# A change to a kernel

A Trainium2 kernel in raw Bass. Each change is traced through the code before it is run; then its result is given, and at the end why.

## The inputs

From the reference program:

~~~python
D_MODEL = 1024
BATCH = 1
SEQ = 256
DEPTH = 1
DEC_BATCH = 8
DEC_SEQ = 1
PAST_LEN = 2048
PAGE_SIZE = 128
CONV_DIM = D_MODEL
CONV_W = 3
HEAD_DIM = 64
N_HEADS = D_MODEL // HEAD_DIM
N_KV = max(N_HEADS // 8, 1)
GROUP = N_HEADS // N_KV
WINDOW = 128
ATTN_BLOCK = 128
ATTN_SCALE = HEAD_DIM ** -0.5
N_BUCKETS = 32
MAX_DISTANCE = 128
NEG_INF = -1e30
N_EXPERTS = 32
TOP_K = 4
D_EXPERT = D_MODEL
SWIGLU_ALPHA = 1.702
SWIGLU_LIMIT = 7.0
MOE_BLOCK = 128
EPS = 1e-5
IN_SPLITS = (CONV_DIM, CONV_DIM, CONV_DIM, N_HEADS * HEAD_DIM, N_KV * HEAD_DIM, N_KV * HEAD_DIM, D_MODEL, D_MODEL)
IN_DIM = sum(IN_SPLITS)
kernel_name = 'hybrid_shortconv_swa_moe_step'
_drawn_inputs = setup_inputs
def setup_inputs(seed: int = 0) -> dict:
    key = jax.random.key(seed)
    ks = jax.random.split(key, 24)
    def nrm(k, shape, s):
        return jax.random.normal(k, shape, jnp.float32) * s
    win_buf = min(WINDOW, PAST_LEN)
    return {
        'x_prompt': nrm(ks[0], (BATCH, SEQ, D_MODEL), 1.0),
        'x_sample': nrm(ks[1], (DEC_BATCH, DEC_SEQ, D_MODEL), 1.0),
        'state_conv': nrm(ks[2], (DEPTH, DEC_BATCH, CONV_W - 1, CONV_DIM), 1.0),
        'cache_k_win': nrm(ks[3], (DEPTH, DEC_BATCH, win_buf, N_KV, HEAD_DIM), 1.0),
        'cache_v_win': nrm(ks[4], (DEPTH, DEC_BATCH, win_buf, N_KV, HEAD_DIM), 1.0),
        'rel_bias': nrm(ks[5], (N_BUCKETS, N_HEADS), 0.5),
        'attn_norm_w': 1.0 + nrm(ks[6], (DEPTH, D_MODEL), 0.01),
        'w_in': nrm(ks[7], (DEPTH, D_MODEL, IN_DIM), D_MODEL ** -0.5),
        'conv_w': nrm(ks[8], (DEPTH, CONV_W, CONV_DIM), CONV_W ** -0.5),
        'q_norm_w': 1.0 + nrm(ks[9], (DEPTH, HEAD_DIM), 0.01),
        'k_norm_w': 1.0 + nrm(ks[10], (DEPTH, HEAD_DIM), 0.01),
        'sinks': nrm(ks[11], (DEPTH, N_HEADS), 0.5),
        'w_out': nrm(ks[12], (DEPTH, D_MODEL, D_MODEL), D_MODEL ** -0.5),
        'ffn_norm_w': 1.0 + nrm(ks[13], (DEPTH, D_MODEL), 0.01),
        'w_router': nrm(ks[14], (DEPTH, D_MODEL, N_EXPERTS), D_MODEL ** -0.5),
        'b_router': nrm(ks[15], (DEPTH, N_EXPERTS), 0.01),
        'w_up': nrm(ks[16], (DEPTH, N_EXPERTS, D_MODEL, 2 * D_EXPERT), D_MODEL ** -0.5),
        'b_up': nrm(ks[17], (DEPTH, N_EXPERTS, 2 * D_EXPERT), 0.01),
        'w_down': nrm(ks[18], (DEPTH, N_EXPERTS, D_EXPERT, D_MODEL), D_EXPERT ** -0.5),
        'b_down': nrm(ks[19], (DEPTH, N_EXPERTS, D_MODEL), 0.01),
    }
def setup_inputs(seed=0):
    import zlib
    import numpy as np
    out = dict(_drawn_inputs(seed))
    spreads = {}
    factors = {'q_norm_w': 8.0,
     'k_norm_w': 4.485,
     'sinks': 41.36,
     'b_up': 8.0,
     'b_down': 8.0,
     'b_router': 2.928}
    for name, (base, spread) in spreads.items():
        noise = np.random.default_rng([zlib.crc32(name.encode()), seed]).standard_normal(out[name].shape)
        drawn = base * np.exp(spread * noise) if base else spread * noise
        out[name] = __import__('jax').numpy.asarray(drawn.astype(out[name].dtype))
    for name, factor in factors.items():
        out[name] = (out[name] * factor).astype(out[name].dtype)
    return out
~~~

## The kernel

This version passes the check below. Parts that the changes do not touch are left out, as marked.

~~~python
from contextlib import ExitStack
import numpy as np
import concourse.bass as bass
from concourse import mybir
from concourse.alu_op_type import AluOpType as ALU
F32 = mybir.dt.float32
BF16 = mybir.dt.bfloat16
I32 = mybir.dt.int32
ACT = mybir.ActivationFunctionType
AX = mybir.AxisListType
D = 1024
SEQ, DEC = 256, 8
NT = SEQ + DEC
KT = D // 128
HD, NKV, GROUP = 64, 2, 8
NH = NKV * GROUP
WIN = 128
REV = 4 * WIN + 1
NBUCKET, MAXDIST = 32, 128
NE, TOPK = 32, 4
FF = 1024
EPS = 1e-5
NEG = -1e30
ALPHA, LIMIT = 1.702, 7.0
TOK = [(0, 128), (128, 128), (256, DEC)]
CAP = 64
PASSES = -(-NT // CAP)
PAIRS = NE // 2
SLOTS = 6
SLOT = 4096
W_IN_CHUNKS, W_OUT_CHUNKS = 13, 2
FIRST_CHUNKS = W_IN_CHUNKS + W_OUT_CHUNKS
ROWS = 4
UP_CHUNKS, DOWN_CHUNKS = 4, 2
PAIR_CHUNKS = UP_CHUNKS + DOWN_CHUNKS
SINGLE = {10: 0, 11: 1}
FIRST_PLACE = {0: 0, 1: 1, 2: 2, 3: 3, 4: 4, 5: 5, 6: 6, 7: 7, 8: 0, 9: 1}
FIRST_ORDER = [0, 1, 11, 2, 3, 10, 7, "8a", 4, "6a", 5, "6b", "refill"]
AHEAD = 7
FIRST_PIECES = [1, 1, 1, 1, 1, 1, 2, 2, 3, 3, 1, 1]
MOVED_BEFORE = {9: 1, 12: 2, 13: 3}
HALF_FREED = FIRST_CHUNKS + 1
FREED = {j: HALF_FREED + n + 1 for n, j in enumerate(FIRST_PLACE)}
UNIT = [1, 2, 3, 0]
UNITS_KEPT = len(UNIT)
ODD, EVEN = 0, -PAIR_CHUNKS
assert 2 * PAIR_CHUNKS % UNITS_KEPT == 0
PAIRS2_TURNS = 2 * PAIR_CHUNKS // UNITS_KEPT
# ... lines 49 to 56 stand in the diff
def filled(c):
    return sum(32 * (n > 0) for n in range(c + 1) if place(n) == place(c))
def before(c, what="w"):
    r = RING.index((what, c)) - SLOTS
    return RING[r][1] + 1 if r >= 0 else 0
def slot(c, s):
    return 100 * c + s
XIN, BG, CG, QC, KC_, VC_, GC, GA = 0, 1024, 2048, 3072, 4096, 4224, 4352, 5376
C_ID, C_IOTA, C_SEL, C_BLK, C_TRI, C_ONE, C_BUCKET, C_N = 0, 128, 193, 227, 355, 483, 611, 739
V_ANORM, V_FNORM, V_CONV, V_QN, V_KN, V_N = 0, 8, 16, 40, 41, 42
def constants():
    c = np.zeros((128, C_N), np.float32)
    p = np.arange(128)
    c[:, C_ID:C_ID + 128] = np.eye(128)
    c[:, C_BLK:C_BLK + 128] = (p[:, None] // HD) == (p[None, :] // HD)
    c[:, C_TRI:C_TRI + 128] = p[:, None] < p[None, :]
    c[:, C_ONE:C_ONE + 128] = 1.0
    c[:, C_IOTA:C_IOTA + CAP + 1] = np.arange(CAP + 1)
    rel = np.arange(128)
    exact = NBUCKET // 2
    far = exact + (np.log(np.maximum(rel, 1).astype(np.float32) / np.float32(exact))
                   / np.float32(np.log(MAXDIST / exact)) * np.float32(NBUCKET - exact)).astype(np.int32)
    bucket = np.where(rel < exact, rel, np.minimum(far, NBUCKET - 1))
    c[0:NBUCKET, C_BUCKET:C_BUCKET + 128] = bucket[None, :] == np.arange(NBUCKET)[:, None]
    c[:, C_SEL:C_SEL + NE + 2] = (p[:, None] % NE) == np.arange(NE + 2)[None, :] % NE
    return c
def tile_list():
    tiles = [("k", 0, 0, 0), ("v", 0, 1, 0)]
    groups = [("q", 0), ("q", 1), ("cg", 0), ("xin", 0), ("bg", 0), ("gc", 0),
              ("cg", 1), ("xin", 1), ("bg", 1), ("gc", 1), ("ga", 0), ("ga", 1)]
    for c, (kind, half) in enumerate(groups):
        tiles += [(kind, c + 1, j, 4 * half + j) for j in range(4)]
    return tiles
TILES = tile_list()
# ... lines 91 to 97 stand in the diff
SECOND_TURNS = (slot(7, 1), slot(9, 4))
SPLIT_STEPS = [slot(9, 6), slot(10, 1), slot(10, 4)]
# ... lines 100 to 110 stand in the diff
             9: (slot(8, 1), slot(8, 2), slot(8, 3), slot(8, 4)),
             10: (slot(9, 1), slot(9, 2), slot(9, 6), slot(10, 0)),
             11: (slot(10, 0), slot(10, 1), slot(10, 3), slot(10, 4)),
             12: (slot(11, 2), slot(11, 3), slot(12, 1), slot(12, 2))}
def moves(u):
    blocks = [(0, qi, kj) for qi in range(4) for kj in range(4) if qi + kj >= 3]
    if UNITS[u][0]:
        blocks += [(1, qi, kj) for qi in range(4) for kj in range(4) if qi + kj <= 3]
    return blocks
def prob_column(u, b, qi, kj):
    j = 4 * b + kj - 3 + qi if UNITS[u][0] else kj
    return slice(32 * j, 32 * j + 32)
def moves_of(u, queue):
    return (moves(u)[::2], moves(u)[1::2])[queue] if u else (moves(u), [])[queue]
MOVED, SYNC_MOVED = ([16 * sum(len(moves_of(v, q)) for v in range(u + 1)) for u in range(len(UNITS))] for q in range(2))
BIAS_MOVES = 12
SPLITS = 3
def plan():
    after = {n: [] for n in range(len(TILES))}
    after.update({slot(c, s): [] for c in SEVEN for s in range(7)})
    after[0].append(("rstd", 0))
# ... lines 132 to 138 stand in the diff
        after[j + 1].append(("square_in", j))
    after[3].append(("v_rows", 0))
# ... lines 141 to 147 stand in the diff
    for n, step in enumerate(SIDE_MOVES):
        after[step].append(("side_move", n))
    for t in range(KT):
        after[FIRST_TAP_STEPS[t]].append(("first_tap", t))
        after[TAP_STEPS[t]].append(("taps", t))
    for n, step in enumerate(STATE_TAP_STEPS):
        after[step].append(("state_taps", n))
    for c in SEVEN:
        for n, step in enumerate(SUM_STEPS[c]):
            after[step].append(("sums", (c, n)))
    for n in after:
        for what in ("turn", "scores", "bias", "peak", "exp", "norm", "values"):
            for u, at in enumerate(UNIT_STEPS):
                if at[("scores", "bias", "peak", "exp", "norm", "turn", "values").index(what)] == n:
                    after[n].append((what, u))
    for n, step in enumerate(SECOND_TURNS):
        after[step].append(("turn", len(UNITS) + 1 + n))
    after[CONV_STEP].append(("conv_rows", 0))
    for n in range(SPLITS):
        after[SPLIT_STEPS[n]].append(("split", n))
    assert not any(after[n] for n in range(len(TILES)) if TILES[n][1] in SEVEN)
    steps = [("anorm", 0), ("s_cols", 0)]
    for n in range(len(TILES)):
        c = TILES[n][1]
        if c not in SEVEN:
            steps.append(("tile", n))
            steps += after[n]
        elif TILES[n][2] == 0:
            for s in range(7):
                steps.append(("slot", (c, s)))
                steps += after[slot(c, s)]
    return steps
STEPS = plan()
V_TURNED, K_TURNED, CACHE_TURNED, QUERIES_MOVED, CONV_TURNED = 1, 2, 3, 4, 5
TURNS = [(0, 0), (1, 0), (0, 1), (1, 1)]
RAW_TILES = 2
COLS = [(2, 0, 8), (0, 0, 4), (0, 4, 4), (1, 0, 4), (1, 4, 2), (1, 6, 2)]
BRANCH = [("out", (2, 0)), ("out", (0, 0)), ("x_cols", 0), ("rms", 2), ("out", (0, 1)), ("x_cols", 1), ("logits", 2),
          ("s_split", 0), ("out", (1, 0)), ("x_cols", 2), ("rms", 0), ("part", (0, 0, 6)), ("groups", 0), ("x_cols", 3),
          ("logits", 0), ("part", (0, 6, KT)), ("half", 0), ("part", (1, 0, 4)), ("count", 0), ("part", (1, 4, 6)),
          ("x_cols", 4), ("part", (1, 6, KT)), ("half", 1), ("ahead", 1), ("x_cols", 5), ("rms", 1), ("logits", 1),
          ("gather", 1), ("count", 1), ("gather", 2)]
FILLS_OF = {"slot": 0, "sides": 0, "sums": 0, "half": 0, "tile": 0, "square_in": 0, "side_move": 0, "q_inverse": 0, "first_tap": 0, "taps": 0, "state_taps": 0, "split": 0, "qknorm": 0, "scores": 0, "bias": 0, "exp": 0, "norm": 0, "turn": 0, "peak": 0, "s_norm": 0, "s_exp": 0, "out": 0, "rms": 0,
            "v_rows": 0, "k_rows": 0, "state_cols": 0, "cache_cols": 0, "conv_rows": 0,
            "s_split": 0, "part": 0, "ahead": 0, "gather": 0, "s_scores": 2, "q_norm": 2}
FILL, _n = {}, 0
for _s in STEPS + BRANCH + [("x_turn", n) for n in range(4)]:
    _n += FILLS_OF.get(_s[0], 1)
    FILL[_s] = _n
PRE_FILLS = _n
PAIR_FILLS = 10
FIRST_FILLS, LAST_FILLS, REGATHER = 6, 7, 4
PAIR_BASE = PRE_FILLS + FIRST_FILLS - PAIR_FILLS
MAIN_FILLS = PRE_FILLS + FIRST_FILLS + PAIR_FILLS * (PAIRS - 2) + LAST_FILLS
OVER_BASE = MAIN_FILLS + REGATHER - PAIR_FILLS * PAIRS
OUTPUTS = [(0, 0), (1, 0), (0, 1), (1, 1)]
EARLY = {0: 2, 1: 2, 2: 2, 3: 2, 4: 2, 5: 4, 6: 2, 7: 2, 8: 2, 9: 2, 10: 2, 11: 2}
LAST_ROWS = {7: (2, 2), 8: (2, 2), 9: (2, 2), 10: (2, 2), 11: (2, 1, 1)}
HN_HALVES = [(0, 0), (1, 0), (0, 1), (1, 1)]
BY_ACT = ("cg", "gc", "ga")
TILE_FULL, DVE_TILES, ACT_TILES = {}, {}, {}
FULL, DVE_READ, ACT_DONE, GATED, GATED_BEFORE, UNITS_BEFORE = {}, {}, {}, {}, {}, {}
LAST = SEVEN[-1]
def counts():
    full = d = a = g = units = 0
    for what, n in STEPS:
        if what == "scores" and UNITS[n][0]:
            units = n + 1
        elif what == "tile":
            DVE_TILES[n], ACT_TILES[n] = d, a
            full += 1
            TILE_FULL[n] = full
            if TILES[n][0] in BY_ACT:
                a += 1
            else:
                d += 1
            g += TILES[n][0] in ("gc", "ga")
        elif what == "slot" and n[1] == 0:
            c = n[0]
            GATED_BEFORE[c] = g
            kind = TILES[2 + 4 * (c - 1)][0]
            gated = kind in ("gc", "ga")
            for s in range(7):
                full += 1
                FULL[c, s] = full
            for name in ("r1", "c11", "w", "c22", "c12", "c21"):
                if name != "c11" or kind in ("bg", "xin"):
                    d += 1
                    DVE_READ[c, name] = d
            for name in ("t1", "c11", "c22", "c12", "c21"):
                if name == "t1" or gated or name == "c11" and kind == "cg":
                    a += 1
                    ACT_DONE[c, name] = a
            for name in ("c22", "c12", "c11", "c21"):
                if gated:
                    g += 1
                    GATED[c, name] = g
# ... lines 245 to 250 stand in the diff
    return chunks[-1] if chunks and UNITS[u][0] else 0
after_seven = [seven_before(u) for u in range(len(UNITS))]
VECS = 4
class Count:
    def __init__(self, sem, base=0):
        self.sem, self.n = sem, base
    def next(self):
        self.n = self.n + 1
        return self.n
def build(nc, x_prompt, x_sample, state_conv, cache_k, cache_v, rel_bias, attn_norm_w, w_in, conv_w, q_norm_w,
          k_norm_w, sinks, w_out, ffn_norm_w, w_router, b_router, w_up, b_up, w_down, b_down, consts,
          y_prompt, y_sample, conv_prompt, k_prompt, v_prompt, conv_sample, k_sample, v_sample):
    with ExitStack() as ctx:
        def sb(name, shape, dt=F32):
            return ctx.enter_context(nc.sbuf_tensor(name, shape, dt))
        def sem(name):
            return ctx.enter_context(nc.semaphore(name))
        ring = sb("ring", [128, SLOTS, SLOT])
        x = sb("x", [128, 3, D])
        hn = sb("hn", [128, 3, D])
        cst = sb("cst", [128, C_N])
        rows = sb("rows", [128, 128])
        cols = sb("cols", [128, V_N])
        rb = sb("rb", [NBUCKET, NH])
        brouter = sb("brouter", [128, NE])
        fnorm = sb("fnorm", [128, KT])
        sink = sb("sink", [128, NKV, GROUP])
        conv_row = sb("conv_row", [128, D])
        state_c = sb("state_c", [128, KT, DEC, 2])
        keys = sb("keys", [128, 1024])
        v_row = keys[:, 0:384].rearrange("p (m f) -> p m f", m=3)
        kR = keys[:, 640:896]
        tmp = sb("tmp", [128, 2, NT])
        rt = sb("rt", [128, NT])
        stat = sb("stat", [128, 64])
        flag = sb("flag", [1, 4], I32)
        AREA = 8 * NT * 4 + KT * (NT + 2) + 2 * NT + 8 * sum(WIDTH) + 8 * WIDTH[1] + 2048 + KT * NT // 4
        area = sb("area", [128, AREA])
        class Area:
            def __init__(self, at):
                self.at = at
            def take(self, n):
                self.at += n
                assert self.at <= AREA
                return area[:, self.at - n:self.at]
        one = Area(0)
        hT = one.take(KT * NT).rearrange("p (k n) -> p k n", k=KT)
        yc = one.take(KT * NT).rearrange("p (k n) -> p k n", k=KT)
        ya = one.take(KT * NT).rearrange("p (k n) -> p k n", k=KT)
        cx = one.take(KT * (NT + 2)).rearrange("p (k n) -> p k n", k=KT)
        kT = one.take(NT)
        vT = one.take(NT)
        qT = one.take(KT * NT).rearrange("p (k n) -> p k n", k=KT)
        xw = qT
        rstd = tmp[:, 1, :]
        squares = [tmp[:, 0, :]] + 2 * [ya[:, 4 + n, :] for n in range(4)]
        q_rows = [cx[:, 6 + g, 2:] for g in range(2)]
        table = [one.take(8 * w).rearrange("p (h s) -> p h s", h=8) for w in WIDTH]
        prob = one.take(8 * WIDTH[1]).rearrange("p (h s) -> p h s", h=8)
        probT = one.take(2048).rearrange("p (b h q) -> p b h q", b=2, h=8)
        hn_flat = hn[:].rearrange("p m d -> p (m d)")
        k_cache = ya.rearrange("p k n -> p (k n)")[:, 0:1024].rearrange("p (b f) -> p b f", b=DEC)
        v_cache = hn_flat[:, 1024:2048].rearrange("p (b f) -> p b f", b=DEC)
        k_cacheT = hn_flat[:, 2048:3072].rearrange("p (b s) -> p b s", b=DEC)
        stab = sb("stab", [128, WIN])
        s_table = conv_row[:, 512:512 + NKV * (WIN + 1)].rearrange("p (kv s) -> p kv s", kv=NKV)
        s_q = conv_row[:, 772:836].rearrange("p (m r) -> p m r", m=2)
        s_prob = hn[:, 2, 0:512].rearrange("p (kv m s) -> p kv m s", kv=NKV, m=2)
        s_probT = hn[:, 2, 512:1024].rearrange("p (kv m r) -> p kv m r", kv=NKV, m=2)
        state_rows = conv_row[:, 0:KT * 32]
        state_blocks = conv_row[:, KT * 32:2 * KT * 32]
        vR = yc[:, 0, 0:SEQ]
# ... lines 323 to 334 left out
        BASE = 2 * KT * NT - SLOT
        at = [BASE + n * SLOT for n in range(4)]
        single = [area[:, at[2]:at[2] + SLOT], area[:, at[3]:at[3] + SLOT]]
# ... lines 338 to 341 left out
        two = Area(at[2])
# ... lines 343 to 354 left out
        assert two.at <= at[3]
        two.at = at[3]
# ... lines 357 to 360 left out
        assert two.at == at[3] + SLOT
# ... lines 362 to 369 left out
        def unit(u):
            if u < SLOTS // 2:
                return ring[:, 2 * u:2 * u + 2, :].rearrange("p a n -> p (a n)")
            return area[:, at[0]:at[0] + 2 * SLOT]
# ... lines 374 to 440 left out
        tile_free_dve = sem("tile_free_dve")
# ... lines 442 to 459 left out
        tap_ready = sem("tap_ready")
        quarters_made = sem("quarters_made")
# ... lines 462 to 589 left out
        def _(sp):
# ... lines 591 to 593 left out
            for n, (dst, src) in enumerate(w_in_chunk(0)):
# ... lines 595 to 599 left out
            for n, (dst, src) in enumerate(w_in_chunk(1)):
# ... lines 601 to 723 left out
            for b in range(PAIR_CHUNKS):
# ... lines 725 to 727 left out
                for h in range(2):
# ... lines 729 to 733 left out
                    for n, size in enumerate(LAST_ROWS[j]):
# ... lines 735 to 738 left out
            def store(fills):
                for k, (m, h) in enumerate(OUTPUTS):
# ... lines 741 to 771 left out
        def _(pool):
# ... lines 773 to 840 left out
            load_table(4)
            move_blocks(1)
            pool.wait_ge(misc_free, FILL["s_values", 0])
            for q in range(4):
                pool.dma_start(raw_up[32 * q:32 * q + 32], b_up[:, 512 * q:512 * q + 512]).then_inc(bias_loaded, 16)
                pool.dma_start(raw_down[32 * q:32 * q + 32], b_down[:, 256 * q:256 * q + 256]).then_inc(bias_loaded, 16)
            move_blocks(2)
            move_blocks(3)
            pool.wait_ge(blocks_turned, CONV_TURNED)
            for q in range(4):
                old, new = (conv_blocks[32 * q + a:32 * q + b].rearrange("p (t r) -> p t r", r=32) for a, b in ((22, 24), (24, 32)))
                pool.dma_start(conv_prompt[0, 0].rearrange("j (t q r) -> q j t r", q=4, r=32)[q], old).then_inc(stored, 16)
                pool.dma_start(conv_sample[0, :, 1, :].rearrange("b (t q r) -> q b t r", q=4, r=32)[q], new).then_inc(stored, 16)
            pool.wait_ge(misc_free, FILL["values", 3])
            pool.wait_ge(bias_cast, SPLITS)
            for c in range(3):
                rows_ = slice(32 * c, 32 * c + 32)
                for q in range(4):
                    part = slice(32 * q, 32 * q + 32)
                    pool.dma_start(bias_up[rows_, 512 * q:512 * q + 512], up_parts[part, c]).then_inc(bias_moved, 16)
                    pool.dma_start(bias_down[rows_, 256 * q:256 * q + 256], down_parts[c][part]).then_inc(bias_moved, 16)
            pool.wait_ge(stored, 16 * 11)
        @block.scalar
        def _(act):
            act.dma_start(x[:, 1, 0:512], x_prompt[0, 128:256, 0:512]).then_inc(x_loaded[1][0], 16)
            act.dma_start(ident, consts[:, C_ID:C_ID + 128]).then_inc(ident_loaded, 16)
            act.dma_start(rows[V_ANORM:V_ANORM + KT, :], attn_norm_w.rearrange("(k p) -> k p", p=128)).then_inc(anorm_loaded, 16)
            act.dma_start(x[:, 1, 512:D], x_prompt[0, 128:256, 512:D]).then_inc(x_loaded[1][1], 16)
            act.dma_start(rows[V_FNORM:V_FNORM + KT, :], ffn_norm_w.rearrange("(k p) -> k p", p=128)).then_inc(vecs_loaded, 16)
            act.dma_start(rows[V_CONV:V_CONV + 3 * KT, :], conv_w.rearrange("j (k p) -> (j k) p", p=128)).then_inc(vecs_loaded, 16)
            act.wait_ge(cleared, 1)
            nc.scalar.activation(stat[:, 63:64], stat[:, 62:63], ACT.Sqrt)
            act.wait_ge(x_loaded[1][0], 16)
            nc.scalar.activation(hn[:, 1, 0:512], x[:, 1, 0:512], ACT.Square, accum_out=stat[:, 1:2])
            act.wait_ge(x_sample_loaded, 16)
            nc.scalar.activation(hn[0:DEC, 2, :], x[0:DEC, 2, :], ACT.Square, accum_out=stat[0:DEC, 2:3])
            def raw_columns(h):
                act.wait_ge(x_halves, 2 * h + 2)
                for k in range(4):
                    o = 1024 + 512 * h + 128 * k
                    ins = nc.scalar.activation(xw[:, 4 * h + k, 128:256], pA[:, o:o + 128], ACT.Copy,
                                               scale=cols[:, V_ANORM + 4 * h + k:V_ANORM + 4 * h + k + 1])
                ins.then_inc(raw_act, 1)
            act.wait_ge(misc_free, FILL["anorm", 0])
            raw_columns(0)
            raw_columns(1)
            act.wait_ge(x_loaded[1][1], 16)
            nc.scalar.activation(hn[:, 1, 512:D], x[:, 1, 512:D], ACT.Square, accum_out=stat[:, 4:5]).then_inc(norm_sq, 1)
            act.wait_ge(norm_in, 1)
            nc.scalar.activation(stat[:, 8:11], stat[:, 8:11], ACT.Sqrt).then_inc(norm_rt, 1)
            act.dma_start(rev_sink, sinks.rearrange("(h a) -> h a", a=1)).then_inc(sink_col_loaded, 16)
            for kv in range(NKV):
                act.dma_start(sink[:, kv, :],
                              bass.AP(sinks.tensor, sinks.offset + kv * GROUP, [[0, 128], [1, GROUP]])).then_inc(sink_loaded, 16)
            sigs = 0
            for what, a in STEPS:
                if what == "square_in":
                    act.wait_ge(tile_free_dve, 1 if a == 0 else a + 2)
                    if a == 5:
                        act.wait_ge(misc_free, FILL["q_sum", 0])
                    src = kT if a == 0 else qT[:, a - 1, :]
                    nc.scalar.activation(squares[a], src, ACT.Square).then_inc(sq_ready, 1)
                elif what == "qknorm":
                    act.wait_ge(misc_free, FILL["square", 0])
                    nc.scalar.activation(squares[0], squares[0], ACT.Sqrt).then_inc(rt_out, 1)
                elif what == "q_sum":
                    act.wait_ge(misc_free, FILL["q_sum", a])
                    nc.scalar.activation(q_rows[a], q_rows[a], ACT.Sqrt).then_inc(rt_out, 1)
                elif what == "first_tap":
                    if a == 0:
                        act.wait_ge(v_moved, 16 * 16)
                        act.wait_ge(vnew_loaded, 16 * 4)
# ... lines 913 to 919 stand in the diff
                    nc.scalar.activation(yc[:, a, 0:SEQ], cx[:, a, 0:SEQ], ACT.Copy,
                                         scale=cols[:, V_CONV + a:V_CONV + a + 1]).then_inc(tap_ready, 1)
                elif what == "side_move":
                    act.wait_ge(h_ready, KT + 4)
                    if a < 2:
                        act.wait_ge(scores_full, 2)
                        act.wait_ge(blocks_turned, QUERIES_MOVED)
                        nc.scalar.activation((side1, side2)[a], (early1, early2)[a], ACT.Copy).then_inc(sides_moved, 1)
                    else:
                        act.wait_ge(misc_free, FILL["s_values", 0])
                        nc.scalar.activation(in_pairs(side4), early4, ACT.Copy).then_inc(sides_moved, 1)
                elif what == "tile":
                    kind, _, _, t = TILES[a]
                    if kind == "cg":
                        act.wait_ge(tile_full, TILE_FULL[a])
                        nc.scalar.activation(cx[:, t, 2:], pB[:, a % 2, 0:NT], ACT.Copy).then_inc(tile_free_act, 1)
                    elif kind in ("gc", "ga"):
                        act.wait_ge(tile_full, TILE_FULL[a])
                        if sigs >= 2:
                            act.wait_ge(sig_used, sigs - 1)
                        else:
                            act.wait_ge(qk_normed, 1)
                        nc.scalar.activation(tmp[:, sigs % 2, :], pB[:, a % 2, 0:NT],
                                             ACT.Sigmoid).then_inc(tile_free_act, 1)
                        sigs += 1
                elif what == "slot":
                    c, s = a
                    gated = (c, "c22") in ACT_DONE
                    if s == 0:
                        act.wait_ge(tile_full, FULL[c, 0])
                        if c - 1 in SEVEN:
                            act.wait_ge(tile_free_dve, DVE_READ[c - 1, "w"])
                        elif GATED_BEFORE[c]:
                            act.wait_ge(sig_used, GATED_BEFORE[c])
                        else:
                            act.wait_ge(qk_normed, 1)
                        nc.scalar.activation(t1, pairs_of(bank_x), ACT.Copy).then_inc(tile_free_act, 1)
                    elif s == 2 and (c, "c11") in ACT_DONE and not gated:
                        act.wait_ge(tile_full, FULL[c, 2])
                        nc.scalar.activation(quarter(cx[:, :, 2:], c, "c11"), pairs_of(bank_x), ACT.Copy).then_inc(tile_free_act, 1)
                    elif s == 2 and gated:
                        act.wait_ge(tile_full, FULL[c, 2])
                        act.wait_ge(tile_free_dve, DVE_READ[c, "r1"])
                        if GATED_BEFORE[c]:
                            act.wait_ge(sig_used, GATED[c - 1, "c11"] if (c - 1, "c11") in GATED else GATED_BEFORE[c])
                        nc.scalar.activation(s_, pairs_of(bank_x), ACT.Sigmoid).then_inc(tile_free_act, 1)
                    elif s >= 4 and gated:
                        name, b = (("c22", c_), ("c12", w_), ("c21", r1))[s - 4]
                        act.wait_ge(tile_free_dve, DVE_READ[c, name])
                        nc.scalar.activation(b, b, ACT.Sigmoid).then_inc(tile_free_act, 1)
                elif what == "exp":
                    width = WIDTH[UNITS[a][0]]
                    act.wait_ge(prob_biased, a + 1)
                    for h in range(8):
                        nc.scalar.activation(prob[:, h, 0:width], prob[:, h, 0:width], ACT.Exp,
                                             bias=stat[:, 16 + h:17 + h], accum_out=stat[:, 24 + h:25 + h])
                    nc.scalar.activation(stat[:, 32:40], stat[:, 32:40], ACT.Exp).then_inc(exp_done, 1)
                elif what == "norm":
                    width = WIDTH[UNITS[a][0]]
                    act.wait_ge(inverse_ready, a + 1)
                    for h in range(8):
                        ins = nc.scalar.activation(prob[:, h, 0:width], prob[:, h, 0:width], ACT.Copy, scale=stat[:, 40 + h:41 + h])
                    ins.then_inc(prob_ready, 1)
                elif what == "split":
                    if a == 0:
                        act.wait_ge(bias_loaded, 16 * 8)
                        act.wait_ge(probT_ready, 3)
                    else:
                        act.wait_ge(bias_left, a)
                    nc.scalar.activation(up_parts[:, a], raw_up, ACT.Copy)
                    nc.scalar.activation(down_parts[a], raw_down, ACT.Copy).then_inc(bias_cast, 1)
                elif what == "s_exp":
# ... lines 992 to 1030 left out
            for n, a in enumerate((2, 0, 1)):
# ... lines 1032 to 1107 left out
            pair(1, "second")
            with act.Fori(2, PAIRS - 1) as i:
                pair(i, "steady")
            pair(PAIRS - 1, "whole")
            act.wait_ge(flag_ready, 1)
            over = act.value_load(flag[0:1, 0:1], min_val=0, max_val=1)
            with act.If(over > 0):
                with act.Fori(1, PASSES) as q:
                    with act.Fori(0, PAIRS) as i:
                        pair(q * PAIRS + i, "over")
        @block.vector
        def _(dve):
            V = nc.vector
            step = Count(dve_step)
            def link(ins):
                ins.then_inc(dve_step, 1)
                dve.wait_ge(dve_step, step.next())
            misc = Count(misc_full)
            def misc_bank():
                n = misc.next()
                dve.wait_ge(misc_full, n)
                return pM[:, (n - 1) % 2, :]
            V.memset(zeros, 0.0).then_inc(warm_ready, 1)
            V.memset(stat[:], 0.0)
            V.memset(state_rows, 0.0)
            V.memset(cx[:, :, 0:2], 0.0)
            for t in (lg, mask, t32, gate):
                V.memset(t[:], 0.0)
            link(V.memset(rev_sb, NEG))
            V.memset(flag_f32[:], 0.0).then_inc(cleared, 1)
            def columns(n):
                m, k0, nk = COLS[n]
                t0, r = TOK[m]
                src = misc_bank()[:, 0:nk * r].rearrange("p (k n) -> p k n", k=nk)
                return V.tensor_copy(x1_cols[:, k0:k0 + nk, :] if m == 1 else hT[:, k0:k0 + nk, t0:t0 + r], src)
            def weighted(k0, nk, t0, r, src):
                return V.tensor_tensor(xw[:, k0:k0 + nk, t0:t0 + r], src.rearrange("p (k n) -> p k n", k=nk),
                                       cols[:, V_ANORM + k0:V_ANORM + k0 + nk].unsqueeze(2).to_broadcast([128, nk, r]),
                                       ALU.mult)
            def squared(h):
                f = slice(512 * h, 512 * h + 512)
                dve.wait_ge(x_loaded[0][h], 16)
                return V.scalar_tensor_tensor(out=hn[:, 0, f], in0=x[:, 0, f], scalar=1.0, in1=x[:, 0, f],
                                              op0=ALU.mult, op1=ALU.mult, accum_out=stat[:, 3 * h:3 * h + 1])
            def finish(c, name):
                nonlocal freed
                kind = TILES[2 + 4 * (c - 1)][0]
                g = {"c11": s_, "c22": c_, "c12": w_, "c21": r1}[name]
                out = quarter(yc, c, name)
                dve.wait_ge(tile_free_act, ACT_DONE[c, name])
                if kind == "gc":
                    dve.wait_ge(tile_free_dve, DVE_READ[c, "r1"])
                    V.tensor_tensor(out, g, out, ALU.mult).then_inc(sig_used, 1)
                else:
                    dve.wait_ge(sig_used, freed)
                    dve.wait_ge(misc_free, misc.n)
                    link(V.tensor_tensor(g, g, quarter(ya, c, name), ALU.mult))
                    V.tensor_tensor(out, g, out, ALU.add).then_inc(sig_used, 1)
                freed += 1
                assert freed == GATED[c, name]
            def seven(c, s):
                gated = (c, "c22") in ACT_DONE
                plain = TILES[2 + 4 * (c - 1)][0] == "cg"
                def read(name, out, a, b):
                    V.tensor_tensor(out, a, pairs_of(b), ALU.add).then_inc(tile_free_dve, 1)
                def place_of(name, g):
                    return quarter(cx[:, :, 2:], c, name) if plain else g
                xin = TILES[2 + 4 * (c - 1)][0] == "xin"
                def times(name, g):
                    if plain:
                        return
                    dve.wait_ge(tile_free_dve, DVE_READ[c, name])
# ... lines 1180 to 1186 stand in the diff
                if s == 0:
                    if (c - 1, "c21") in GATED:
                        finish(c - 1, "c21")
                    return
                if s != 2 or not (gated or plain):
                    dve.wait_ge(tile_full, FULL[c, s])
                if s == 1:
                    dve.wait_ge(tile_free_act, ACT_DONE[c, "t1"])
                    if (c - 1, "c21") in GATED:
                        dve.wait_ge(sig_used, GATED[c - 1, "c21"])
                    elif c - 1 in SEVEN:
                        dve.wait_ge(tile_free_dve, DVE_READ[c - 1, "c21"])
                    read("r1", r1, t1, bank_y)
                elif s == 2 and not (gated or plain):
                    if xin:
                        dve.wait_ge(tile_free_act, ACT_DONE[c - 1, "c11"])
                        dve.wait_ge(tile_free_dve, DVE_READ[c - 1, "c21"])
                    out = quarter(cx[:, :, 2:] if xin else yc, c, "c11")
                    V.tensor_tensor(out, pairs_of(bank_x), out, ALU.mult).then_inc(tile_free_dve, 1)
                elif s == 3:
                    read("w", w_, t1, bank_y)
                elif s == 4:
                    dve.wait_ge(tile_free_dve, DVE_READ[c, "w"])
                    read("c22", place_of("c22", c_), w_, bank_u)
                    if not gated:
                        times("c22", c_)
                elif s == 5:
                    read("c12", place_of("c12", w_), w_, bank_v)
                    if gated:
                        finish(c, "c22")
                    else:
                        times("c12", w_)
                elif s == 6:
                    if gated:
                        finish(c, "c12")
                    read("c21", place_of("c21", r1), r1, bank_u)
                    if not gated:
                        times("c21", r1)
                    else:
                        finish(c, "c11")
                        if c == LAST:
                            finish(c, "c21")
            def add_weights(c, n):
                a11, a12, a21, a22 = weights(c)
                s1, s2, s3, s4 = weight_sums(c)
                done = 4 * SEVEN.index(c)
                if n == 0:
                    dve.wait_ge(*weights_loaded(c))
                    if before(c, "s"):
                        dve.wait_ge(ring_free, before(c, "s"))
                elif n == 1:
                    dve.wait_ge(sums_ready, done + 1)
                elif n == 3:
                    dve.wait_ge(sums_ready, done + 2)
                out, x0, x1, op = ((s1, a21, a22, ALU.add), (s2, s1, a11, ALU.subtract),
                                   (s3, a11, a21, ALU.subtract), (s4, a12, s2, ALU.subtract))[n]
                V.tensor_tensor(out, x0, x1, op).then_inc(sums_ready, 1)
            freed = 0
            for what, a in STEPS:
                if what == "slot":
                    seven(*a)
                elif what == "sums":
                    add_weights(*a)
                elif what == "sides":
                    if a in (1, 3):
                        dve.wait_ge(h_ready, KT + (1 if a == 1 else 2))
                    side, x0, x1 = ((early1, b12, b11), (early2, b22, early1), (side3[0], b22, b12),
                                    (early4, in_pairs(b21), in_pairs(early2)), (side3[1], b22, b12))[a]
                    V.tensor_tensor(side, x0, x1, ALU.subtract).then_inc(h_ready, 1)
                elif what == "anorm":
                    V.tensor_copy(cols[:, V_ANORM:V_ANORM + KT], misc_bank()[:, 0:KT]).then_inc(misc_free, 1)
                    dve.wait_ge(misc_free, FILL["anorm", 0])
# ... lines 1259 to 1280 left out
                elif what == "tile":
                    kind, c, j, t = TILES[a]
                    src = pB[:, a % 2, 0:NT]
                    if j == 0 and (c - 1, "c21") in GATED:
                        finish(c - 1, "c21")
# ... lines 1286 to 1427 left out
                elif what == "s_scores":
# ... lines 1429 to 1441 left out
                elif what == "s_norm":
# ... lines 1443 to 1448 left out
                elif what == "s_turn":
                    V.tensor_copy(s_probT.rearrange("p kv m r -> p (kv m r)"), misc_bank()).then_inc(misc_free, 1)
                elif what == "s_values":
# ... lines 1452 to 1602 left out
            for n, a in enumerate((2, 0, 1)):
# ... lines 1604 to 1784 left out
        def _(pe):
# ... lines 1786 to 1803 left out
            def product(c, s):
                a11, a12, a21, a22 = weights(c)
                s1, s2, s3, s4 = weight_sums(c)
                early = c in EARLY_SIDES
# ... lines 1808 to 1811 left out
                opening = c - 1 not in SEVEN
# ... lines 1813 to 1821 left out
                elif s == 1:
                    pe.wait_ge(sums_ready, 4 * SEVEN.index(c) + 2)
# ... lines 1824 to 1835 left out
                elif s == 4:
                    pe.wait_ge(sums_ready, 4 * SEVEN.index(c) + 3)
# ... lines 1838 to 1840 left out
                    if not opening:
                        pe.wait_ge(tile_free_dve, DVE_READ[c - 1, "c21"])
                elif s == 5:
                    pe.wait_ge(sums_ready, 4 * SEVEN.index(c) + 4)
                    if not opening:
                        pe.wait_ge(tile_free_dve, DVE_READ[c - 1, "c12"])
                elif s == 6:
# ... lines 1848 to 1851 left out
                    pe.wait_ge(tile_free_dve, DVE_READ[c, "c22"])
# ... lines 1853 to 1864 left out
            for what, a in STEPS:
# ... lines 1866 to 1879 left out
                elif what == "rstd":
                    b = misc_bank()
                    pe.wait_ge(norm_inv, 1)
                    for m, (t0, r) in enumerate(TOK):
# ... lines 1884 to 1891 left out
                elif what == "tile":
# ... lines 1893 to 1897 left out
                    if j < 2 and c - 1 in SEVEN:
# ... lines 1899 to 1936 left out
                elif what == "slot":
# ... lines 1938 to 1960 left out
                elif what == "scores":
# ... lines 1962 to 1966 left out
                    if after_seven[a]:
                        pe.wait_ge(tile_free_dve, DVE_READ[after_seven[a], "c21"])
# ... lines 1969 to 1993 left out
                elif what == "s_scores":
# ... lines 1995 to 2003 left out
                elif what == "s_turn":
# ... lines 2005 to 2009 left out
                elif what == "s_values":
# ... lines 2011 to 2022 left out
            def out_part(a, n, k0, k1):
# ... lines 2024 to 2026 left out
                for k in range(k0, k1):
                    if a == n == 0 and k == KT - 2:
                        pe.wait_ge(sig_used, GATED[LAST, "c21"])
# ... lines 2030 to 2056 left out
            for what, a in BRANCH:
                if what == "out":
# ... lines 2059 to 2061 left out
                    if a == 2:
                        for ch in (W_IN_CHUNKS, W_IN_CHUNKS + 1):
                            pe.wait_ge(ring_full[place(ch)], filled(ch))
                        for k0 in (0, 4):
                            pe.wait_ge(sig_used, GATED[LAST, "c12"] if k0 else GATED[LAST - 1, "c21"])
# ... lines 2067 to 2183 left out
            def pair(g, pairs2, odd, kind, halves=False, pair1=False, pair2=False, left_over=None):
# ... lines 2185 to 2296 left out
                def gate_turn(b, freed=False):
                    pe.wait_ge(gpick_ready, g + 1)
                    for m, (t0, r) in enumerate(TOK):
# ... lines 2300 to 2324 left out
                def own_scatters(k):
                    for n, (m, h) in enumerate(OUTPUTS):
# ... lines 2327 to 2492 left out
def kernel(**inputs):
# ... lines 2494 to 2504 left out
    for n, shape in enumerate(_OUTS):
# ... lines 2506 to 2509 left out
~~~

## The check

Each version is built for the chip and then run in the instruction-level simulator with its race detector on. The run must end, and the outputs must be finite and agree with the reference within bounds. A version can fail by a data race, a semaphore race, a deadlock, NaN or inf, wrong values, a read of memory that it has not written, or a refusal by the build. The simulator fills memory that was never written with NaN and refuses most reads of bytes that still belong to an earlier tile.

## Change 1, to the kernel above

~~~diff
--- before.py
+++ after.py
@@ -49,8 +49,8 @@
 HALF_PAIRS = (1, 2)
 PAIR1_FREED = HALF_FREED + len(FIRST_PLACE)
 LOOP_FREED = PAIR1_FREED + 2 * PAIR_CHUNKS - PAIR_CHUNKS
-SEVEN = (3, 5, 6, 7, 8, 9, 10, 11, 12)
-EARLY_SIDES = (3, 5)
+SEVEN = (3, 4, 5, 6, 7, 8, 9, 10, 11, 12)
+EARLY_SIDES = (3, 4, 5)
 RING = [(what, c) for c in range(FIRST_CHUNKS) for what in (("w", "s") if c in SEVEN else ("w",))]
 def place(c, what="w"):
     return (RING.index((what, c)) - len(RING)) % SLOTS
@@ -91,7 +91,7 @@
 CHUNK_COL = {"q": QC, "cg": CG, "xin": XIN, "bg": BG, "gc": GC, "ga": GA}
 UNITS = [(0, 0), (1, 0), (1, 4), (0, 4)]
 WIDTH = [WIN, WIN + 32]
-UNIT_STEPS = [(slot(3, 2), slot(3, 4), slot(3, 4), slot(3, 6), slot(3, 6), slot(5, 4), slot(5, 6)),
+UNIT_STEPS = [(slot(3, 2), slot(3, 4), slot(3, 4), slot(4, 0), slot(4, 2), slot(5, 4), slot(5, 6)),
               (slot(5, 0), slot(5, 1), slot(5, 2), slot(5, 3), slot(5, 4), slot(7, 0), slot(7, 3)),
               (slot(7, 0), slot(7, 0), slot(7, 2), slot(7, 3), slot(8, 0), slot(9, 4), slot(9, 6)),
               (slot(9, 3), slot(9, 5), slot(9, 6), slot(10, 0), slot(10, 2), slot(11, 1), slot(11, 3))]
@@ -100,11 +100,12 @@
 CONV_STEP = slot(10, 2)
 SIDE_STEPS = [5, 6, 7, 8, slot(9, 0)]
 STATE_TAP_STEPS = [6, slot(7, 4)]
-FIRST_TAP_STEPS = [15, 16, 17, 17, slot(8, 5), slot(8, 5), slot(8, 6), slot(8, 6)]
-TAP_STEPS = [16, 17, slot(5, 0), slot(5, 0), slot(8, 6), slot(8, 6), slot(9, 1), slot(9, 1)]
+FIRST_TAP_STEPS = [slot(4, 5), slot(4, 5), slot(4, 6), slot(4, 6), slot(8, 5), slot(8, 5), slot(8, 6), slot(8, 6)]
+TAP_STEPS = [slot(4, 6), slot(4, 6), slot(5, 1), slot(5, 1), slot(8, 6), slot(8, 6), slot(9, 1), slot(9, 1)]
 SIDE_MOVES = [slot(5, 2), slot(5, 4), slot(6, 0)]
 SUM_STEPS = {3: (7, 8, 9, slot(3, 0)),
-             5: (slot(3, 1), slot(3, 2), slot(3, 6), 14),
+             4: (slot(3, 1), slot(3, 2), slot(3, 4), slot(3, 6)),
+             5: (slot(4, 0), slot(4, 1), slot(4, 4), slot(5, 2)),
              6: (slot(5, 3), slot(5, 5), slot(6, 0), slot(6, 1)),
              7: (slot(6, 4), slot(6, 6), slot(7, 2), slot(7, 3)),
              8: (slot(7, 4), slot(7, 5), slot(7, 6), slot(8, 0)),
@@ -132,7 +133,7 @@
     after[1].append(("vectors", 0))
     after[0].append(("square_in", 0))
     after[2] += [("square", 0), ("qknorm", 0), ("bias_table", 0)]
-    for g, at in enumerate(((6, 7, 8, 9), (slot(3, 1), slot(3, 3), slot(3, 5), 14))):
+    for g, at in enumerate(((6, 7, 8, 9), (slot(3, 1), slot(3, 3), slot(3, 5), slot(4, 1)))):
         for n, what in enumerate((("q_sum", g), ("q_inverse", g), ("q_norm", (g, 0)), ("q_norm", (g, 1)))):
             after[at[n]].append(what)
     for j in range(1, 9):
@@ -141,7 +142,7 @@
     after[5].append(("k_rows", 0))
     after[5].append(("state_cols", 0))
     after[7].append(("cache_cols", 0))
-    for n, what in ((15, "s_scores"), (16, "s_exp"), (17, "s_norm"), (slot(5, 3), "s_turn"), (slot(5, 5), "s_values")):
+    for n, what in ((slot(4, 2), "s_scores"), (slot(4, 4), "s_exp"), (slot(4, 6), "s_norm"), (slot(5, 3), "s_turn"), (slot(5, 5), "s_values")):
         after[n].append((what, 0))
     for n, step in enumerate(SIDE_STEPS):
         after[step].append(("sides", n))
@@ -245,6 +246,7 @@
         elif what == "slot" and n[1] == 4:
             UNITS_BEFORE[n[0]] = units
 counts()
+MADE_BEFORE = {4: 0, 8: 3 * (4 in SEVEN)}
 AFTER_XIN = [c for c in SEVEN if STEPS.index(("slot", (c, 0))) > STEPS.index(("sides", 4))]
 def seven_before(u):
     chunks = [n[0] for what, n in STEPS[:STEPS.index(("scores", u))] if what == "slot" and n[1] == 6]
@@ -913,7 +915,7 @@
                         act.wait_ge(kv_stored, 16 * 16)
                     c = 4 if a < 4 else 8
                     if c in SEVEN:
-                        act.wait_ge(quarters_made, 2 if a % 4 < 2 else 3)
+                        act.wait_ge(quarters_made, MADE_BEFORE[c] + (2 if a % 4 < 2 else 3))
                         act.wait_ge(tile_free_dve, DVE_READ[c, "c12"])
                     else:
                         act.wait_ge(tile_free_dve, DVE_TILES[TILES.index(("xin", c, a % 4, a))] + 1)
@@ -1180,7 +1182,7 @@
                     if xin:
                         out = quarter(cx[:, :, 2:], c, name)
                         V.tensor_tensor(out, g, out, ALU.mult).then_inc(quarters_made, 1)
-                        dve.wait_ge(quarters_made, ("c22", "c12", "c21").index(name) + 1)
+                        dve.wait_ge(quarters_made, MADE_BEFORE[c] + ("c22", "c12", "c21").index(name) + 1)
                     else:
                         out = quarter(yc, c, name)
                         link(V.tensor_tensor(out, g, out, ALU.mult))
~~~

### Trace

**Step 1, the hunks.**
1. `SEVEN` gains 4 and `EARLY_SIDES` gains 4. `RING`, `place`, `before`, `filled`, `counts()` and the matmul and DVE paths of chunk 4 follow.
2. Unit 0's exp moves from `slot(3, 6)` to `slot(4, 0)` and its norm from `slot(3, 6)` to `slot(4, 2)`.
3. The first taps and taps of tiles 0 to 3 move into slots of chunks 4 and 5. Sums appear for chunk 4, and the sums of chunk 5 move.
4. The last `q_norm` of group 1 moves from 14 to `slot(4, 1)`.
5. `s_scores`, `s_exp` and `s_norm` move to `slot(4, 2)`, `slot(4, 4)` and `slot(4, 6)`.
6. `MADE_BEFORE` is a new name.
7. and 8. The `quarters_made` waits on ACT and DVE gain that offset.

**Step 2, step names.** `after` has keys `range(len(TILES))` and `slot(c, s)` for c in `SEVEN`, so 400 to 406 now exist. Chunk 4 is xin half 0, tiles 14 to 17. The assertion refuses anything hung on a tile of a seven chunk. The old steps 14 to 17 appear in `SUM_STEPS[5]`, both tap lists, the q group and the s list, and every one is replaced. Of the plain tile steps, `SIDE_STEPS` and `STATE_TAP_STEPS` use 5 to 8 only. The assertion holds.

**Step 3, ring.** `RING` grows from 24 to 25 entries: 0w, 1w, 2w, 3w, 3s, 4w, 4s, 5w, and so on, with cw at index 2c-3 for c = 3 to 13.
- `place` counts from the end, so 14w stays at (24-25)%6 = 5 and 13w at 4. The expert units see the same tail.
- The head shifts: 0w at 5, 1w at 0, 3w at 2, 3s at 3, 4w at 4, 4s at 5.
- 4s reuses 0w's slot. `before(4, "s")` is `RING[0][1] + 1` = 1, and its sum at `slot(3, 1)` waits `ring_free` >= 1, long met.
- 5w has r = 1 and value 2; 5s has r = 2 and value 3; 6w has r = 3 and value 4, meaning chunk 3 is freed. The first sum of 6 is at `slot(5, 3)`, after that.
- 7w needs 5, and its sum is at `slot(6, 4)`. 13w has r = 17, which is 10w, and value 11, as before.

No wait points at a chunk not yet consumed. Whether an early buffer sits at a fixed ring index is in omitted lines.

**Step 4, sums.** Does `done = 4 * SEVEN.index(c)` match issue order? Chunk 3 ends at `slot(3, 0)` with 4. Chunk 4 issues at (3,1), (3,2), (3,4), (3,6), reaching 8. Chunk 5 issues at (4,0), (4,1), (4,4), (5,2), reaching 12, and chunk 6 starts at (5,3). The order is monotone. PE at (5,1) waits 4*2+2 = 10, given at (4,1). At (5,4) it waits 11, given at (4,4). At (5,5) it waits 12, given after (5,2), whose DVE work needs only product 2. No cycle arises.

**Step 5, `quarters_made`.** Chunk 4 increments in `times` for c22, c12 and c21, giving 1, 2, 3. c11 increments `tile_free_dve` instead. `MADE_BEFORE[4]` = 0. Chunk 8 then reaches 4, 5, 6 and waits 3+1, 3+2, 3+3. ACT for taps 4 and 5 waits 3+2 = 5, and for 6 and 7 waits 6. Without the offset chunk 8 would pass early, but both printed waits carry it. Only DVE increments, in program order, each followed by its own wait. The keys 4 and 8 are exactly the xin chunks: the groups put q at 1 and 2, cg at 3, xin at 4, and cg, xin at 7 and 8.

**Step 6, chunk 4 on DVE.** At s = 1 it waits ACT's t1 and `DVE_READ[3, "c21"]`, because chunk 3 read r1 for c21. At s = 2 it multiplies bank_x into `cx`, after `ACT_DONE[3, "c11"]` and `DVE_READ[3, "c21"]`. Are c22 and c12 of chunk 3 in `cx` before `times` multiplies them? They precede c21 on the same counter, so the same wait covers them. `counts()` adds an extra d for c11 when the kind is xin, and the code increments once there. `out` and bank_x are one PSUM input and one SBUF input, which is legal.

**Step 7, banks and buffers.** ACT writes t1 for chunk 4 after `DVE_READ[3, "w"]`, and for chunk 5 after `DVE_READ[4, "w"]`. Could chunk 5's r1 overwrite chunk 4's while it is multiplied? DVE itself waited `quarters_made` >= 3 in `times`. PE at (4,4) waits `DVE_READ[3, "c21"]` for bank_u, at (4,5) `DVE_READ[3, "c12"]` for bank_v, and at (4,6) `DVE_READ[4, "c22"]`. The handoff of bank_x and bank_y is in omitted lines. `after_seven[1]` becomes 4, and scores 1 after (5,0) waits `DVE_READ[4, "c21"]`, given at (4,6).

**Step 8, taps.** ACT taps 0 and 1 at (4,5) wait `quarters_made` 2, made by DVE in that slot; 2 and 3 at (4,6) wait 3. Both also wait `DVE_READ[4, "c12"]`, which covers c11. The waits on `v_moved` and `kv_stored` at tap 0 protect `yc` rows 1 to 3, which those DMAs read and taps 1 to 3 overwrite. DVE taps 0 and 1 come at (4,6), before chunk 5's c11 multiply at (5,2); taps 2 and 3 come at (5,1), before c22 at (5,4). This is the spacing of chunks 8 and 9. The DVE tap body is omitted.

**Step 9, the s chain against unit 0.** `s_scores` is appended to 402 before the unit loop adds `norm`, so it now runs ahead of unit 0's norm; earlier it came after.
- Does it clobber `stat[:, 16:48]`, live from peak to norm? The DVE body of `s_scores` is left out, so no printed line settles this.
- Could a DMA needed by `s_scores` sit behind `move_blocks(0)` on a queue, which would wait for that norm? Those lines are left out too; no printed line makes such a cycle.
- The q order holds: the last `q_norm` at (4,1) precedes `s_scores` at (4,2).
- Exp at (4,0) follows bias and peak at (3,4), and `s_exp` at (4,4) follows norm on ACT.

**Step 10, early sides.** Chunk 4 reads the early sides that chunks 3 and 5 read, and the first move is at (5,2), gated by `scores_full` 2. `side3[1]` is written at (9,0), and `AFTER_XIN` still starts at 10. `FILL` is rebuilt from the same `STEPS` for every engine, so its counts follow the moves.

**Step 11, forecast.** No printed line leads to a fault. The riskiest new access is chunk 8 sharing `quarters_made` with chunk 4, closed by `MADE_BEFORE[c] + (2 if a % 4 < 2 else 3)` and its DVE twin. What remains is the new order of `s_scores` before norm, and fixed ring positions, both in omitted lines. A pass is expected; a deadlock or race in the s chain would be the likeliest miss.

Verdict before the run: it passes the check (chance of passing: 70 in 100).

### Result

The version passed the check. It also gave the right result on a Trainium2 chip.

## Why change 1 passed

A near version failed with a data race:

~~~text
RaceCondition: Single-core race (core 0)
READ(area) without proper synchronization with prior op WRITE(area) which is DVE instruction #202, but this READ is only synchronized with DVE instructions through #201.
Prior Instruction I-1626 : DVE TensorTensor wait:S[tile_free_dve]>=42 out=[dt.float32@area_set+7534:[[17264, 128], [266, 2], [1, 132]]] in=[dt.float32@rt_set:[[264, 128], [1, 264]], dt.float32@area_set+7534:[[17264, 128], [266, 2], [1, 132]]] op=AluOpType.mult  update:S[quarters_made]++1
[cut]
~~~

From that version to this one:

~~~diff
--- before.py
+++ after.py
@@ -247,4 +247,5 @@
             UNITS_BEFORE[n[0]] = units
 counts()
+MADE_BEFORE = {4: 0, 8: 3 * (4 in SEVEN)}
 AFTER_XIN = [c for c in SEVEN if STEPS.index(("slot", (c, 0))) > STEPS.index(("sides", 4))]
 def seven_before(u):
@@ -915,5 +916,5 @@
                     c = 4 if a < 4 else 8
                     if c in SEVEN:
-                        act.wait_ge(quarters_made, 2 if a % 4 < 2 else 3)
+                        act.wait_ge(quarters_made, MADE_BEFORE[c] + (2 if a % 4 < 2 else 3))
                         act.wait_ge(tile_free_dve, DVE_READ[c, "c12"])
                     else:
@@ -1182,5 +1183,5 @@
                         out = quarter(cx[:, :, 2:], c, name)
                         V.tensor_tensor(out, g, out, ALU.mult).then_inc(quarters_made, 1)
-                        dve.wait_ge(quarters_made, ("c22", "c12", "c21").index(name) + 1)
+                        dve.wait_ge(quarters_made, MADE_BEFORE[c] + ("c22", "c12", "c21").index(name) + 1)
                     else:
                         out = quarter(yc, c, name)
~~~

The riskiest sharing is `quarters_made`. With 4 in `SEVEN`, both xin chunks (4 and 8) increment it: chunk 4 leaves it at 3, and chunk 8 takes it to 4, 5, 6. ACT's first tap 4 must wait for 5, which `MADE_BEFORE[c] + (2 if a % 4 < 2 else 3)` gives; the DVE twin carries the same offset.

The near version waits for 2 there, a value chunk 4 has already passed. Only `DVE_READ[8, "c12"]` then holds the tap. Recounted: 10 DVE tiles, then chunks 3 to 7 add 5, 6, 6, 5, 5, making 37; chunk 8's r1, c11, w, c22, c12 give 42. That is the `tile_free_dve` wait of the racing write. The write's offset 7534 is `cx` base 6336 plus 4*266 + 2 + 132: tiles 4 and 5, second token half, chunk 8's c12 multiply.

So the order reaches the add (likely #201) but not the multiply #202. The reader is cut; it is likely ACT's first tap. The rule comes from code and message: the wait must cover the multiply, not only the add before it. Before the change chunk 8 alone counted, so 2 and 3 were right.

The trace in hindsight. The forecast was right. Step 5 decided it: "Without the offset chunk 8 would pass early" is what the near version's message shows, and its values 3+2 = 5 and 6 recount correctly. Ring places in step 3, sums 10, 11, 12 in step 4 and `after_seven[1]` = 4 in step 7 also recount.

Left-out lines carried part of steps 3 (fixed ring positions), 7 (bank_x and bank_y handoff), 8 (the DVE tap body) and 9 (`s_scores` ahead of unit 0's norm, the `stat` columns, the DMA queues). The pass settles these for the checker's run, and the right chip result agrees with it; neither shows which unseen line protects them.

To carry over. When a second chunk starts to increment a semaphore whose waits use absolute counts, add the earlier chunk's total to every later wait, on the other engine and on the incrementing engine itself. Check that the waits together cover the last write, not only the operation before it.
